# A change to a kernel

A Trainium2 kernel in raw Bass. Each change is traced through the code before it is run; then its result is given, and at the end why.

## The inputs

From the reference program:

~~~python
D_MODEL = 1024
BATCH = 1
SEQ = 512
DEPTH = 2
CTX_LEN = 256
GRID_W = 64
MIX_WIDTH = D_MODEL
RET_HEADS = 4
RET_WIDTH = MIX_WIDTH // 4
RET_DV = RET_WIDTH // RET_HEADS
RET_DK = RET_DV // 2
GLA_HEADS = 4
GLA_WIDTH = MIX_WIDTH // 4
GLA_DV = GLA_WIDTH // GLA_HEADS
GLA_DK = GLA_DV // 2
GLA_RANK = 16
GLA_TAU = 16.0
GQA_WIDTH = MIX_WIDTH - RET_WIDTH - GLA_WIDTH
GQA_HEAD_DIM = 64
GQA_HEADS = GQA_WIDTH // GQA_HEAD_DIM
GQA_KV_HEADS = 2
GQA_GROUP = GQA_HEADS // GQA_KV_HEADS
D_FF = 4 * D_MODEL
SCAN_CHUNK = 64
Q_BLOCK = 128
ROPE_BASE = 10000.0
NORM_EPS = 1e-6
IN_SPLIT_SIZES = (RET_HEADS * RET_DK, RET_HEADS * RET_DK, RET_WIDTH, RET_WIDTH,
                  GLA_HEADS * GLA_DK, GLA_HEADS * GLA_DK, GLA_WIDTH, GLA_WIDTH, 2 * GLA_RANK,
                  GQA_WIDTH, GQA_KV_HEADS * GQA_HEAD_DIM, GQA_KV_HEADS * GQA_HEAD_DIM)
IN_WIDTH = sum(IN_SPLIT_SIZES)
kernel_name = 'hybrid_ret_gla_gqa_prefix_dit_block'
_drawn_inputs = setup_inputs
def setup_inputs(seed: int = 0) -> dict:
    key = jax.random.key(seed)
    ks = jax.random.split(key, 20)
    nrm = lambda k, shape, s: jax.random.normal(k, shape, jnp.float32) * s
    ret_logit0 = jnp.asarray(np.log(2.0 ** (5.0 + np.arange(RET_HEADS)) - 1.0), dtype=jnp.float32)
    return {
        'x': nrm(ks[0], (BATCH, SEQ, D_MODEL), 1.0),
        'c': nrm(ks[1], (BATCH, D_MODEL), 1.0),
        'ctx': nrm(ks[2], (BATCH, CTX_LEN, D_MODEL), 1.0),
        'c_ctx': nrm(ks[3], (D_MODEL,), 1.0),
        'mod_w': nrm(ks[4], (DEPTH, D_MODEL, 6 * D_MODEL), 0.5 * D_MODEL ** -0.5),
        'mod_b': nrm(ks[5], (DEPTH, 6 * D_MODEL), 0.01),
        'attn_norm_g': 1.0 + nrm(ks[6], (DEPTH, D_MODEL), 0.05),
        'mlp_norm_g': 1.0 + nrm(ks[7], (DEPTH, D_MODEL), 0.05),
        'w_in': nrm(ks[8], (DEPTH, D_MODEL, IN_WIDTH), D_MODEL ** -0.5),
        'w_out': nrm(ks[9], (DEPTH, MIX_WIDTH, D_MODEL), MIX_WIDTH ** -0.5),
        'ret_decay_logit': ret_logit0 + nrm(ks[10], (DEPTH, 2, RET_HEADS), 0.01),
        'gla_gate_w': nrm(ks[11], (DEPTH, 2, GLA_RANK, GLA_HEADS * GLA_DK), GLA_RANK ** -0.5),
        'gla_gate_b': nrm(ks[12], (DEPTH, 2, GLA_HEADS * GLA_DK), 0.1),
        'qk_norm_g': 1.0 + nrm(ks[13], (DEPTH, 2, GQA_HEAD_DIM), 0.05),
        'mlp_w1': nrm(ks[14], (DEPTH, D_MODEL, D_FF), D_MODEL ** -0.5),
        'mlp_w2': nrm(ks[15], (DEPTH, D_FF, D_MODEL), D_FF ** -0.5),
        'final_norm_g': 1.0 + nrm(ks[16], (D_MODEL,), 0.05),
    }
def setup_inputs(seed=0):
    import zlib
    import numpy as np
    out = dict(_drawn_inputs(seed))
    spreads = {}
    factors = {'attn_norm_g': 2.922, 'gla_gate_b': 8.0, 'qk_norm_g': 8.0}
    for name, (base, spread) in spreads.items():
        noise = np.random.default_rng([zlib.crc32(name.encode()), seed]).standard_normal(out[name].shape)
        drawn = base * np.exp(spread * noise) if base else spread * noise
        out[name] = __import__('jax').numpy.asarray(drawn.astype(out[name].dtype))
    for name, factor in factors.items():
        out[name] = (out[name] * factor).astype(out[name].dtype)
    return out
~~~

## The kernel

This version passes the check below. Parts that the changes do not touch are left out, as marked.

~~~python
from contextlib import ExitStack
import concourse.bass as bass
from concourse import mybir
F32 = mybir.dt.float32
F32R = mybir.dt.float32r
ALU = mybir.AluOpType
ACT = mybir.ActivationFunctionType
AX = mybir.AxisListType
P = 128
D = 1024
KT = D // P
CTX, LAT = 256, 512
T = CTX + LAT
TT = T // P
DEPTH = 2
CH = 64
NCH = T // CH
FF = 4 * D
NFG = FF // D
EPS = 1e-6
RING = 4
SLAB = 256
DK, DV = 32, 64
HD = 64
HQ = 8
# ... lines 26 to 33 stand in the diff
COLS_FG = 16
COLS_L = 24
L_MODB, L_AG, L_MG, L_QG, L_KG, L_GB, L_RD, L_N = 0, 48, 56, 64, 65, 66, 68, 70
# ... lines 37 to 43 stand in the diff
        mixed.append(slab)
        take = 2 if s < 6 else 1
        mixed += rest[:take]
# ... lines 47 to 72 stand in the diff
        def sb(name, shape, dt=F32, stack=ctx):
            return stack.enter_context(nc.sbuf_tensor(name, shape, dt))
        sems = {}
        def sem(name):
            if name not in sems:
                sems[name] = ctx.enter_context(nc.semaphore(name))
            return sems[name]
        xT = sb("xT", [P, KT, T])
        raw = sb("raw", [P, RING, KT, SLAB])
# ... lines 82 to 88 stand in the diff
        modv = sb("modv", [P, DEPTH, N_MOD, 2])
        silu_c = sb("silu_c", [P, KT, 2])
# ... lines 91 to 96 stand in the diff
            nacc = sb("nacc", [P, T], F32, own)
            nrs = sb("nrs", [P, T], F32, own)
        s_diag = sb("s_diag", [P, 2, NCH, 2 * DV])
        mask_f, mask_b, ident, ones, blocks = (squares[:, i, :] for i in range(5))
        with ExitStack() as own:
            g2 = sb("g2", [P, 2, T], F32, own)
            bcum = sb("bcum", [P, 2, T], F32, own)
            q_dec = sb("q_dec", [P, 2, T], F32, own)
            k_dec = sb("k_dec", [P, 2, T], F32, own)
            k2T = sb("k2T", [P, 2, TT, P], F32, own)
# ... lines 107 to 112 stand in the diff
            qsq = sb("qsq", [P, 2, T], F32, own)
            qrs = sb("qrs", [P, 2, T], F32, own)
            k_dup = sb("k_dup", [P, 2, T], F32, own)
# ... lines 116 to 126 left out
        ret_q = sb("ret_q", [P, T])
        ret_k = sb("ret_k", [P, T])
        gla_q = sb("gla_q", [P, T])
        gla_k = sb("gla_k", [P, T])
        low = sb("low", [32, T])
        ret_v = sb("ret_v", [P, TT, 256])
        gla_v = sb("gla_v", [P, TT, 256])
        att_v = sb("att_v", [P, TT, P])
        att_k = sb("att_k", [P, T])
        y = sb("y", [P, 8, T])
        pair = [ctx.enter_context(nc.psum_tensor(f"pair{i}", [P, 1024], F32)) for i in range(4)]
        raw_ready = [sem(f"raw_ready{i}") for i in range(RING)]
        cols_ready, consts_ready, x_ready = sem("cols_ready"), sem("consts_ready"), sem("x_ready")
# ... lines 140 to 145 stand in the diff
        steps = {"dve": 0, "act": 0}
        def dve_link(ins):
            steps["dve"] += 1
            ins.then_inc(dve_step, 1)
            nc.vector.wait_ge(dve_step, steps["dve"])
        def act_link(ins):
            steps["act"] += 1
            ins.then_inc(act_step, 1)
            nc.scalar.wait_ge(act_step, steps["act"])
        def phase_w(phase):
            return sum(s[0] == "w" for s in phases[phase])
        def at(phase, j, i):
            n = first_slab[phase] + j
# ... lines 159 to 183 stand in the diff
                n = first_slab[phase] + j
# ... lines 185 to 202 stand in the diff
                    dst, src = dst[:, 0:KT * wd], d["w_in"][layer, :, KT * c0:KT * (c0 + wd)]
                elif item[1] == "out":
                    src = d["w_out"][layer, item[2]]
# ... lines 206 to 220 stand in the diff
                    with sp.Fori(0, repeats[p]) as i:
                        for j in range(len(phases[p])):
                            load(p, j, i)
                else:
                    for j in range(len(phases[p])):
# ... lines 226 to 233 stand in the diff
                sp.wait_ge(sem("out_ready"), k + 1)
                sp.dma_start(d["out"][:, k, :], nout[:, k % 2, :]).then_inc(sem(f"out_stored{k % 2}"), 16)
            sp.wait_ge(sem("out_stored0"), 16 * KT // 2)
            sp.wait_ge(sem("out_stored1"), 16 * KT // 2)
        @block.tensor
        def _(pe):
# ... lines 240 to 251 stand in the diff
                        last = mm(o, raw[:, slot, k, t * P:(t + 1) * P], silu_c[:, k, :], start=(k == 0), stop=(k == KT - 1))
                last.then_inc(mod_done, 1)
            def unit(phase, j, i, half, first):
                item = phases[phase][j]
                layer = int(phase[-1])
                _, _, u, _ = at(phase, j, i)
                u = u + half
                pe.wait_ge(w_lo_ready, u + 1)
                if not (phase == "in0" and j == 0):
                    pe.wait_ge(unit_evacuated, u - 1)
# ... lines 262 to 275 stand in the diff
                        if item[1] == "2":
                            pe.wait_ge(u_lo_ready, (KT * NFG * layer + k + 1) + KT * i)
                        else:
                            nh = KT * h_count[phase] + k + 1
                            pe.wait_ge(h_lo_ready, nh)
                    for n, (w, a) in enumerate(((w_hi, a_hi), (w_hi, a_lo), (w_lo, a_hi))):
                        for t0, width, c0 in spans(layer, item, half):
                            last = mm(out[0:m, c0:c0 + width], w[:, par, k, 0:m], a[:, k, t0:t0 + width],
# ... lines 284 to 296 stand in the diff
                    last = mm(pair[2][:, t0:t0 + width], ones, nacc[:, t0:t0 + width], start=True, stop=True)
                last.then_inc(sem("norm_sum_ready"), 1)
            def scans(layer, ty):
                S = lambda name: sem(f"{name}_{layer}_{ty}")
                v = (ret_v, gla_v)[ty]
                first = 0 if layer == 0 else CTX // P
                if ty == 1:
                    pe.wait_ge(unit_evacuated, 2 * first_w[f"in{layer}"] + 20)
# ... lines 305 to 372 left out
            def attention(layer):
# ... lines 374 to 429 left out
                for n in range(len(items)):
# ... lines 431 to 434 left out
                        weigh(n - 1)
                    if n >= 2 and (n - 2) % HQ == HQ - 1:
# ... lines 437 to 444 stand in the diff
                pe.wait_ge(unit_evacuated, 2 * first_w[f"in{layer}"] + 20)
                if layer == 0:
                    pe.wait_ge(mod_evacuated, first_m["out0"])
                scans(layer, 0)
                scans(layer, 1)
# ... lines 450 to 457 stand in the diff
            F = nc.scalar.activation
            def split_hi(phase, j, i, half):
                item = phases[phase][j]
                slot, ready, u, _ = at(phase, j, i)
                u = u + half
                act.wait_ge(raw_ready[slot], ready)
                if not (phase == "in0" and j == 0):
                    act.wait_ge(unit_done, u - 1)
                if units_of(item) == 1:
                    src = raw[:, slot].rearrange("p k c -> p (k c)")[:, 0:KT * 32].rearrange("p (k c) -> p k c", k=KT)
                    F(w_hi[:, 0, :, 0:32], src, ACT.Copy).then_inc(w_hi_ready, 2)
# ... lines 469 to 481 stand in the diff
                        cnt = (KT * NFG * layer + m + 1) + KT * i
                        _, _, u, _ = at(phase, j, i)
                        act.wait_ge(unit_done, u + half + 1)
                        full = u_full[:, half, t_from:]
                        if not (layer == 0 and m < 2):
                            act.wait_ge(u_lo_ready, cnt - 2)
                        F(full, pair[half][:, 0:T - t_from], ACT.Relu).then_inc(relu_ready, 1)
                        act.wait_ge(unit_evacuated, u + half + 1)
                        F(u_hi[:, m, t_from:], full, ACT.Copy).then_inc(u_hi_ready, 1)
            def norm(n, lat_only, final=False):
                t_from = CTX if lat_only else 0
                for k in range(KT):
# ... lines 494 to 496 left out
                    else:
                        act.wait_ge(unit_evacuated, units_before_norm[n] - KT + k + 1)
# ... lines 499 to 577 left out
            def root(S, n, t_from):
# ... lines 579 to 582 left out
                F(qrs[:, n % 2, t_from:], qrs[:, n % 2, t_from:], ACT.Exp, scale=-0.5).then_inc(S("qrs_ready"), 1)
            def split_y(layer):
                t_from = 0 if layer == 0 else CTX
# ... lines 586 to 595 stand in the diff
                scans(layer, 0)
                scans(layer, 1)
                attention(layer)
# ... lines 599 to 606 stand in the diff
            V = nc.vector
            shuffles = {w: [(p // (2 * w)) * 2 * w + (p % (2 * w) + w) % (2 * w) for p in range(32)] for w in (8, 16)}
            def split_lo(phase, j, i, half):
                item = phases[phase][j]
                slot, ready, u, _ = at(phase, j, i)
                u = u + half
                dve.wait_ge(raw_ready[slot], ready)
                if units_of(item) == 1:
                    dve.wait_ge(w_hi_ready, u + 2)
                    src = raw[:, slot].rearrange("p k c -> p (k c)")[:, 0:KT * 32].rearrange("p (k c) -> p k c", k=KT)
                    V.tensor_tensor(w_lo[:, 0, :, 0:32], src, w_hi[:, 0, :, 0:32].bitcast(F32),
                                    ALU.subtract).then_inc(w_lo_ready, 2)
                else:
                    dve.wait_ge(w_hi_ready, u + 1)
# ... lines 621 to 635 stand in the diff
                _, _, u, _ = at(phase, j, i)
                u = u + half
                ps = pair[half]
                sp = spans(layer, item, half)
                lat = len(sp) == 1
                if item[1] == "in":
                    if units_of(item) == 1:
                        dve.wait_ge(unit_done, u + 2)
                        V.tensor_copy(low[:], ps[0:32, 0:T]).then_inc(unit_evacuated, 2)
# ... lines 645 to 653 stand in the diff
                    return
                m = 2 * item[2] + half
                dve.wait_ge(unit_done, u + 1)
                t_from = CTX if lat else 0
                if item[1] == "1":
                    cnt = (KT * NFG * layer + m + 1) + KT * i
                    dve.wait_ge(relu_ready, cnt)
                    full = u_full[:, half, t_from:]
                    V.tensor_tensor(full, full, ps[:, 0:T - t_from], ALU.mult).then_inc(unit_evacuated, 1)
                    dve.wait_ge(u_hi_ready, cnt)
                    V.tensor_tensor(u_lo[:, m, t_from:], full, u_hi[:, m, t_from:].bitcast(F32),
                                    ALU.subtract).then_inc(u_lo_ready, 1)
                    return
                gt = (GT_A if item[1] == "out" else GT_M) + m
                for t0, t1, s in ([] if lat else [(0, CTX, 1)]) + [(CTX, T, 0)]:
                    c0 = t0 - t_from
                    last = V.scalar_tensor_tensor(out=xT[:, m, t0:t1], in0=ps[:, c0:c0 + t1 - t0],
# ... lines 671 to 680 stand in the diff
                base = COLS_L + L_N * l + L_MODB
                n = item[2] + (4 * i if phase == "mlp0" else 0)
                if phase == "mlp0":
                    out = modv[:, l].rearrange("p (n t) s -> p n (t s)", t=2)[:, bass.ds(n, 1), :].rearrange("p n (t s) -> p (n t) s", s=2)
                    bias = cols[:, base:base + N_MOD].rearrange("p (n t) -> p n t", t=2)[:, bass.ds(n, 1), :]
                    bias = bias.rearrange("p n (t s) -> p (n t) s", s=1)
                else:
                    out = modv[:, l, 2 * n:2 * n + 2, :]
# ... lines 689 to 708 stand in the diff
                l, sc = n // 2, (SC_A, SC_M)[n % 2]
# ... lines 710 to 714 left out
                for k in range(1, KT):
                    dve.wait_ge(sem("norm_sq_ready"), KT * n + k + 1)
                    a = nsq[:, 0, rows] if k == 1 else nacc[:, rows]
                    ins = V.tensor_tensor(nacc[:, rows], a, nsq[:, k % 2, rows], ALU.add)
                    ins.then_inc(sem("norm_sq_used"), 2 if k == 1 else 1)
# ... lines 720 to 760 left out
            def scans(layer, ty):
                S = lambda name: sem(f"{name}_{layer}_{ty}")
                t_from = 0 if layer == 0 else CTX
# ... lines 764 to 769 left out
                else:
                    gb = COLS_L + L_N * layer + L_GB
                    for dr in range(2):
                        dve.wait_ge(S("z_ready"), dr + 1)
                        dve_link(V.tensor_scalar(g2[:, dr], pair[2 + dr][:, 0:T], cols[:, gb + dr:gb + dr + 1], None, ALU.add))
                        V.scalar_tensor_tensor(out=bcum[:, dr], in0=g2[:, dr], scalar=-1.0, in1=g2[:, dr], op0=ALU.mult,
                                               op1=ALU.min).then_inc(S("negabs_ready"), 1)
                    for dr in range(2):
# ... lines 778 to 783 stand in the diff
                qs, ks = ((1.0, KSCALE), (KSCALE, 1.0))[ty]
                for dr in range(2):
# ... lines 786 to 792 left out
                    V.tensor_tensor(bcum[:, dr].rearrange("p (c i) -> p c i", i=CH),
                                    k_dec[:, dr].rearrange("p (c i) -> p c i", i=CH),
                                    decs[:, dr, :].rearrange("p (c i) -> p c i", i=1).to_broadcast([P, NCH, CH]),
                                    ALU.mult).then_inc(S("k2_ready"), 1)
                dve.wait_ge(S("k2T_in_psum"), 1)
                V.tensor_copy(k2T[:, 0].rearrange("p t c -> p (t c)"), pair[0][:, 0:T]).then_inc(S("k2T_ready0"), 1)
                for dr in range(2):
# ... lines 800 to 802 left out
                    for a, b in zip(path, path[1:]):
                        kv = pair[2 + dr][:, 512 * (a % 2) + DV * (a // 2):512 * (a % 2) + DV * (a // 2) + DV]
                        ins = V.scalar_tensor_tensor(out=state[:, dr, b, :], in0=state[:, dr, a, :],
# ... lines 806 to 894 left out
            def split_y(layer):
                t_from = 0 if layer == 0 else CTX
                for k in range(KT):
                    dve.wait_ge(h_hi_ready, (8, 32)[layer] + k + 1)
                    V.tensor_tensor(h_lo[:, k, t_from:], y[:, k, t_from:], h_hi[:, k, t_from:].bitcast(F32),
# ... lines 900 to 906 stand in the diff
                                              in1=cols[:, rd:rd + 2], op0=ALU.mult, op1=ALU.min)
# ... lines 908 to 911 left out
            V.tensor_tensor(silu_c[:], silu_c[:], cols[:, 0:16].rearrange("p (k s) -> p k s", s=2),
                            ALU.mult).then_inc(sem("silu_c_ready"), 1)
            dve.wait_ge(sem("lgam_softplus"), 1)
            for l in range(DEPTH):
                rd = COLS_L + L_N * l + L_RD
# ... lines 917 to 924 stand in the diff
                scans(layer, 0)
                scans(layer, 1)
                attention(layer)
                split_y(layer)
# ... lines 929 to 936 stand in the diff
            for layer in range(DEPTH):
# ... lines 938 to 943 stand in the diff
                        for h in range(4):
                            rows = slice(32 * h, 32 * h + 32)
                            nc.gpsimd.tensor_copy(s_diag[rows, dr, :, DV * (h % 2):DV * (h % 2) + DV],
                                                  state[rows, dr]).then_inc(sem(f"s_diag_ready_{layer}_{ty}"), 1)
def kernel(**inputs):
# ... lines 949 to 956 left out
    def slabs(w, groups):
# ... lines 958 to 962 left out
    arrays = {}
    arrays["xT"] = tiles(np.concatenate([a["ctx"][0], a["x"][0]], axis=0).T)
    arrays["mod_w"] = slabs(a["mod_w"], 1)[:, 0]
    arrays["w_out"] = slabs(a["w_out"], 1)[:, 0]
    w1 = a["mlp_w1"].reshape(DEPTH, D, NFG, D).transpose(0, 2, 1, 3)
    arrays["w_1"] = slabs(w1, 1)[:, :, 0].reshape(DEPTH * NFG, 4, P, KT * SLAB)
    arrays["w_2"] = slabs(a["mlp_w2"], NFG).reshape(DEPTH * NFG, 4, P, KT * SLAB)
    win = a["w_in"].reshape(DEPTH, KT, P, W_IN).transpose(0, 2, 1, 3)
    arrays["w_in"] = np.concatenate([win[..., c:c + w].reshape(DEPTH, P, KT * w) for c, w in W_IN_SLABS], axis=2)
    def col(v):
        return v.reshape(-1, P).T
    parts = [np.stack([col(a["c"][0]), col(a["c_ctx"])], axis=2).reshape(P, 2 * KT), col(a["final_norm_g"])]
    for l in range(DEPTH):
        parts += [col(a["mod_b"][l]), col(a["attn_norm_g"][l]), col(a["mlp_norm_g"][l]),
                  np.tile(a["qk_norm_g"][l, 0], 2)[:, None], np.tile(a["qk_norm_g"][l, 1], 2)[:, None],
# ... lines 978 to 993 left out
    arrays["rope"] = table
    i, j = np.meshgrid(np.arange(P), np.arange(P), indexing="xy")
# ... lines 996 to 1002 stand in the diff
    build(nc, drams)
    r = run(nc, [{f"in_{k}": v for k, v in arrays.items()}], core_ids=[0])
    return r.results[0]["out"].transpose(2, 1, 0).reshape(1, LAT, D)
~~~

## The check

Each version is built for the chip and then run in the instruction-level simulator with its race detector on. The run must end, and the outputs must be finite and agree with the reference within bounds. A version can fail by a data race, a semaphore race, a deadlock, NaN or inf, wrong values, a read of memory that it has not written, or a refusal by the build. The simulator fills memory that was never written with NaN and refuses most reads of bytes that still belong to an earlier tile.

## Change 1, to the kernel above

~~~diff
--- before.py
+++ after.py
@@ -26,8 +26,9 @@
 KSCALE = DK ** -0.5
 TAU = 16.0
 W_IN = 2336
-W_IN_SLABS = [(0, 256), (256, 256), (512, 256), (768, 256), (1024, 256), (1280, 256), (1536, 32),
-              (1568, 256), (1824, 256), (2080, 256)]
+W_IN_SLABS = [(256, 256), (0, 256), (512, 256), (1024, 256), (1536, 32), (768, 256), (1280, 256),
+              (2080, 256), (1568, 256), (1824, 256)]
+(RET_V, RET_QK, RET_G, GLA_V, GLA_LOW, GLA_QK, GLA_G, ATT_KV, ATT_Q01, ATT_Q23) = range(10)
 N_MOD = 6 * D // P
 SH_A, SC_A, GT_A, SH_M, SC_M, GT_M = (KT * i for i in range(6))
 COLS_C = 0
@@ -37,7 +38,7 @@
 def layer_program():
     win = [("w", "in", s) for s in range(len(W_IN_SLABS))]
     phases = {}
-    phases["start"] = [("m", 0, n) for n in range(8)]
+    phases["start"] = [("pm"[n % 2], 0, n) for n in range(8)]
     rest = [("m", 0, n) for n in range(8, 24)]
     mixed = []
     for s, slab in enumerate(win):
@@ -47,26 +48,54 @@
         rest = rest[take:]
     assert not rest
     phases["in0"] = mixed
-    mods = iter([("m", 1, n) for n in range(8)])
-    phases["out0"] = [("w", "out", 0), next(mods), next(mods), ("w", "out", 1), next(mods), next(mods), next(mods),
-                      next(mods), next(mods), ("w", "out", 2), ("w", "out", 3), next(mods)]
+    m = [("m", 1, n) for n in range(8)]
+    w = [("w", "out", s) for s in range(4)]
+    phases["out0"] = [w[0], m[0], m[1], w[1], m[2], m[3], m[4], m[5], m[6], w[2], w[3], m[7]]
     phases["mlp0"] = [("w", "1", 0), ("w", "1", 1), ("m", 1, 8), ("w", "1", 2), ("w", "1", 3), ("m", 1, 9),
                       ("w", "2", 0), ("w", "2", 1), ("m", 1, 10), ("w", "2", 2), ("w", "2", 3), ("m", 1, 11)]
     phases["in1"] = win
-    phases["out1"] = [("w", "out", s) for s in range(4)]
+    phases["out1"] = w
     phases["mlp1"] = [("w", "1", s) for s in range(4)] + [("w", "2", s) for s in range(4)]
     return phases
+def units_of(item):
+    return 1 if item[1:] == ("in", GLA_LOW) else 2
+def work_items(slabs):
+    out, waiting, values = [], [], []
+    made = 0
+    for j, item in enumerate(slabs):
+        if item[0] != "w":
+            waiting.append((item[0], j))
+            if j + 1 < len(slabs) and slabs[j + 1][0] != "w":
+                continue
+            at = [n for n, o in enumerate(out) if o[0] == "u"]
+            halves = [n for n in at if out[n][1] == out[at[-1]][1]] if at else []
+            if len(halves) == 2 and len(waiting) > 1:
+                out[halves[0] + 1:halves[0] + 1] = waiting[:len(waiting) // 2]
+                out += waiting[len(waiting) // 2:]
+            else:
+                out += waiting
+            waiting = []
+            continue
+        for half in range(units_of(item)):
+            out.append(("u", j, half))
+            if values:
+                out.append(("t", values.pop()))
+            if item[1] == "in" and (item[2] in (RET_V, GLA_V) or (item[2], half) == (ATT_KV, 1)):
+                values.append(made)
+                made += 1
+    return out
 def build(nc, d):
     phases = layer_program()
     order = ["start", "in0", "out0", "mlp0", "in1", "out1", "mlp1"]
     repeats = {p: NFG if p.startswith("mlp") else 1 for p in order}
     first_slab, first_w, first_m = {}, {}, {}
     ns = nw = nm = 0
+    is_mod = lambda s: s[0] != "w"
     for p in order:
         first_slab[p], first_w[p], first_m[p] = ns, nw, nm
         ns += repeats[p] * len(phases[p])
         nw += repeats[p] * sum(s[0] == "w" for s in phases[p])
-        nm += repeats[p] * sum(s[0] == "m" for s in phases[p])
+        nm += repeats[p] * sum(is_mod(s) for s in phases[p])
     flat = [s[0] for p in order for _ in range(repeats[p]) for s in phases[p]]
     ctx = ExitStack()
     with ctx:
@@ -82,7 +111,6 @@
         w_hi = sb("w_hi", [P, 2, KT, P], F32R)
         w_lo = sb("w_lo", [P, 2, KT, P], F32R)
         rope = sb("rope", [P, 4, LAT])
-        scan_mask = sb("scan_mask", [P, T])
         squares = sb("squares", [P, 5, P])
         cols = sb("cols", [P, COLS_L + DEPTH * L_N])
         gate_w = sb("gate_w", [32, DEPTH, 2, P])
@@ -91,6 +119,7 @@
         gain = sb("gain", [P, KT, 2])
         lgam = sb("lgam", [P, DEPTH, 2])
         small = sb("small", [P, 64])
+        mod_acc = sb("mod_acc", [P, 2, SLAB])
         decs = sb("decs", [P, 2, NCH])
         with ExitStack() as own:
             nsq = sb("nsq", [P, 2, T], F32, own)
@@ -107,6 +136,7 @@
             state = sb("state", [P, 2, NCH, DV], F32, own)
             probs = sb("probs", [P, 2, 2, P], F32, own)
             ptmp = sb("ptmp", [P, 2, 2, P], F32, own)
+            scan_mask = sb("scan_mask", [P, T], F32, own)
         with ExitStack() as own:
             rope_sw = sb("rope_sw", [P, LAT], F32, own)
             rope_t = sb("rope_t", [P, LAT], F32, own)
@@ -140,6 +170,7 @@
         w_hi_ready, w_lo_ready = sem("w_hi_ready"), sem("w_lo_ready")
         unit_done, unit_evacuated = sem("unit_done"), sem("unit_evacuated")
         mod_done, mod_evacuated = sem("mod_done"), sem("mod_evacuated")
+        mod_acc_ready, mod_acc_step = sem("mod_acc_ready"), sem("mod_acc_step")
         h_hi_ready, h_lo_ready = sem("h_hi_ready"), sem("h_lo_ready")
         relu_ready, u_hi_ready, u_lo_ready = sem("relu_ready"), sem("u_hi_ready"), sem("u_lo_ready")
         dve_step, act_step = sem("dve_step"), sem("act_step")
@@ -159,25 +190,44 @@
             per = len(phases[phase])
             kinds = [s[0] for s in phases[phase]]
             assert repeats[phase] == 1 or per % RING == 0
-            w = first_w[phase] + kinds[:j].count("w") + i * kinds.count("w")
-            m = first_m[phase] + kinds[:j].count("m") + i * kinds.count("m")
+            per_w = kinds.count("w")
+            w = first_w[phase] + kinds[:j].count("w") + i * per_w
+            m = first_m[phase] + j - kinds[:j].count("w") + i * (per - per_w)
             return n % RING, 16 * (n // RING + 1) + 16 * (per // RING) * i, 2 * w, m
         units_before_norm = {1: 2 * first_w["mlp0"], 2: 2 * first_w["in1"], 3: 2 * first_w["mlp1"],
                              4: 2 * (first_w["mlp1"] + 8 * NFG)}
         def cuts(t_from):
             return ((t_from, 512 - t_from), (512, T - 512))
-        def units_of(item):
-            return 1 if item[1:] == ("in", 6) else 2
         def spans(layer, item, half):
             if layer == 1 and not (item[1] == "in" and (item[2], half) in CTX_UNITS):
                 return [(CTX, LAT, 0)]
             return [(0, 512, 0), (512, 256, 512)]
-        CTX_UNITS = {(0, 1), (1, 0), (1, 1), (3, 1), (4, 0), (4, 1), (6, 0), (9, 0), (9, 1)}
-        TOKEN_MAJOR = {(1, 0), (1, 1), (4, 0), (4, 1), (9, 1)}
+        CTX_UNITS = {(RET_V, 0), (RET_V, 1), (RET_QK, 1), (GLA_V, 0), (GLA_V, 1), (GLA_QK, 1), (GLA_LOW, 0), (ATT_KV, 0),
+                     (ATT_KV, 1)}
+        value_place = [4, 5, 6, 7, 7]
+        turned = [ret_v[:, :, 0:P], ret_v[:, :, P:2 * P], gla_v[:, :, 0:P], gla_v[:, :, P:2 * P], att_v[:]]
+        work = {p: work_items(phases[p]) for p in order}
+        def m_by_dve(m, phase, j, i):
+            return m - 4 if phase != "start" else j // 2
+        def split_next(split, phase, n, i):
+            later = [o for o in work[phase][n + 1:] if o[0] == "u"]
+            if later:
+                split(phase, later[0][1], i, later[0][2])
+            elif repeats[phase] > 1 and not (isinstance(i, int) and i == repeats[phase] - 1):
+                split(phase, 0, i + 1, 0)
+            elif order.index(phase) + 1 < len(order):
+                split(order[order.index(phase) + 1], 0, 0, 0)
+        def value_unit(layer, n):
+            p = f"in{layer}"
+            j = phases[p].index(("w", "in", (RET_V, RET_V, GLA_V, GLA_V, ATT_KV)[n]))
+            return at(p, j, 0)[2] + (0, 1, 0, 1, 1)[n]
+        def mod_number(phase, j):
+            return j - [s[0] for s in phases[phase]][:j].count("w")
         block = ctx.enter_context(nc.Block())
         @block.sync
         def _(sp):
             sp.dma_start(cols[:], d["cols"]).then_inc(cols_ready, 16)
+            sp.dma_start(squares[:], d["squares"]).then_inc(cols_ready, 16)
             def load(phase, j, i):
                 item = phases[phase][j]
                 slot, _, _, _ = at(phase, j, i)
@@ -185,18 +235,19 @@
                 if n >= RING:
                     before = flat[:n - RING + 1]
                     per = len(phases[phase])
-                    for r in range(1, repeats[phase]):
-                        now, nxt = flat[:n + (r - 1) * per - RING + 1], flat[:n + r * per - RING + 1]
-                        assert nxt.count("w") - now.count("w") == phase_w(phase), "slab pattern changes into the loop"
+                    step = {kind: 0 for kind in "wmp"}
                     if repeats[phase] > 1:
-                        later = flat[:n + len(phases[phase]) - RING + 1]
-                        dw, dm = later.count("w") - before.count("w"), later.count("m") - before.count("m")
-                    else:
-                        dw = dm = 0
-                    split_by, used_by = 2 * before.count("w") + 2 * dw * i, before.count("m") + dm * i
+                        for r in range(1, repeats[phase]):
+                            now, nxt = flat[:n + (r - 1) * per - RING + 1], flat[:n + r * per - RING + 1]
+                            found = {kind: nxt.count(kind) - now.count(kind) for kind in "wmp"}
+                            assert r == 1 or found == step, "the slab pattern changes into the loop"
+                            step = found
+                    waits = [(sm, each * before.count(kind) - less + each * step[kind] * i)
+                             for sm, each, less, kind in ((mod_done, 2, 1, "p"), (mod_acc_ready, 1, 0, "m"),
+                                                          (w_lo_ready, 2, 0, "w")) if before.count(kind)]
                 layer = int(phase[-1]) if phase != "start" else 0
                 dst = raw[:, slot].rearrange("p k c -> p (k c)")
-                if item[0] == "m":
+                if item[0] != "w":
                     src = d["mod_w"][item[1], item[2] + (4 * i if phase == "mlp0" else 0)]
                 elif item[1] == "in":
                     c0, wd = W_IN_SLABS[item[2]]
@@ -206,15 +257,13 @@
                 else:
                     src = d["w_" + item[1]][layer * NFG + i, item[2]]
                 if repeats[phase] > 1:
-                    sp.compute_val(split_by)
-                    if dm:
-                        sp.compute_val(used_by)
+                    for _, value in waits:
+                        if not isinstance(value, int):
+                            sp.compute_val(value)
                     sp.compute_val(src.offset * 4)
                 if n >= RING:
-                    if before.count("m"):
-                        sp.wait_ge(mod_done, used_by)
-                    if before.count("w"):
-                        sp.wait_ge(w_lo_ready, split_by)
+                    for sm, value in waits:
+                        sp.wait_ge(sm, value)
                 sp.dma_start(dst, src).then_inc(raw_ready[slot], 16)
             for p in order:
                 if repeats[p] > 1:
@@ -226,8 +275,6 @@
                         load(p, j, 0)
                         if p == "start" and j == 3:
                             sp.dma_start(xT[:], d["xT"]).then_inc(x_ready, 16)
-                            sp.dma_start(squares[:], d["squares"]).then_inc(consts_ready, 16)
-                            sp.dma_start(scan_mask[:], d["scan_mask"]).then_inc(consts_ready, 16)
                             sp.dma_start(gate_w[:], d["gate_w"]).then_inc(consts_ready, 16)
                             sp.dma_start(rope[:], d["rope"]).then_inc(consts_ready, 16)
             for k in range(KT):
@@ -240,12 +287,22 @@
             mm = nc.tensor.matmul
             def mod_slab(phase, j, i):
                 slot, ready, _, m = at(phase, j, i)
+                kind = phases[phase][j][0]
                 if phase == "start" and j == 0:
                     pe.wait_ge(sem("silu_c_ready"), 1)
-                pe.wait_ge(raw_ready[slot], ready)
+                if kind == "p":
+                    pe.wait_ge(raw_ready[slot], ready)
                 if phase != "start" or j >= 2:
                     pe.wait_ge(mod_evacuated, m - 1)
-                par = (first_m[phase] + [s[0] for s in phases[phase]][:j].count("m")) % 2
+                par = (first_m[phase] + mod_number(phase, j)) % 2
+                if kind == "m":
+                    pe.wait_ge(mod_acc_ready, m_by_dve(m, phase, j, i) + 1)
+                    for t in range(2):
+                        for s in range(2):
+                            last = mm(pair[3][:, 512 * par + 2 * t + s:512 * par + 2 * t + s + 1],
+                                      mod_acc[:, s, t * P:(t + 1) * P], ones[:, 0:1], start=True, stop=True)
+                    last.then_inc(mod_done, 1)
+                    return
                 for t in range(2):
                     o = pair[3][:, 512 * par + 2 * t:512 * par + 2 * t + 2]
                     for k in range(KT):
@@ -262,14 +319,6 @@
                 par = half
                 out = pair[par]
                 a_hi, a_lo = (u_hi, u_lo) if item[1] == "2" else (h_hi, h_lo)
-                if item[1] == "in" and (item[2], half) in TOKEN_MAJOR:
-                    for t in range(TT):
-                        for k in range(KT):
-                            for n, (a, w) in enumerate(((a_hi, w_hi), (a_hi, w_lo), (a_lo, w_hi))):
-                                last = mm(out[:, t * P:(t + 1) * P], a[:, k, t * P:(t + 1) * P], w[:, par, k, :],
-                                          start=(k == 0 and n == 0), stop=(k == KT - 1 and n == 2))
-                    last.then_inc(unit_done, 1)
-                    return
                 m = 32 if units_of(item) == 1 else P
                 for k in range(KT):
                     if first:
@@ -284,13 +333,22 @@
                                       start=(k == 0 and n == 0), stop=(k == KT - 1 and n == 2))
                 last.then_inc(unit_done, 2 if units_of(item) == 1 else 1)
             h_count = {"in0": 0, "out0": 1, "mlp0": 2, "in1": 3, "out1": 4, "mlp1": 5}
+            def turn_values(layer, n):
+                u_made = value_unit(layer, n)
+                pe.wait_ge(unit_evacuated, u_made + 1)
+                if n or layer:
+                    pe.wait_ge(sem("values_copied"), 5 * layer + n)
+                for t in range(TT):
+                    last = nc.tensor.transpose(pair[2][:, t * P:(t + 1) * P], y[:, value_place[n], t * P:(t + 1) * P], ident)
+                last.then_inc(sem("values_turned"), 1)
             def products(phase, i=0):
-                for j, item in enumerate(phases[phase]):
-                    if item[0] == "m":
+                for kind, j, *half in work[phase]:
+                    if kind == "t":
+                        turn_values(int(phase[-1]), j)
+                    elif kind == "u":
+                        unit(phase, j, i, half[0], half[0] == 0 and phases[phase][j][2] == 0)
+                    else:
                         mod_slab(phase, j, i)
-                    else:
-                        for half in range(units_of(item)):
-                            unit(phase, j, i, half, half == 0 and (item[2] == 0))
             def norm_sum(n):
                 pe.wait_ge(sem("norm_sq_used"), KT * (n + 1))
                 for t0, width in cuts(CTX if n >= 3 else 0):
@@ -437,8 +495,9 @@
                         turn_back((n - 2) // HQ)
                 weigh(len(items) - 1)
                 turn_back(len(items) // HQ - 1)
+            pe.wait_ge(cols_ready, 32)
             products("start")
-            pe.wait_ge(consts_ready, 64)
+            pe.wait_ge(consts_ready, 32)
             norm_sum(0)
             for layer in range(DEPTH):
                 products(f"in{layer}")
@@ -450,8 +509,9 @@
                 attention(layer)
                 products(f"out{layer}")
                 norm_sum(2 * layer + 1)
-                with pe.Fori(0, NFG) as i:
+                with pe.Fori(0, NFG - 1) as i:
                     products(f"mlp{layer}", i)
+                products(f"mlp{layer}", NFG - 1)
                 norm_sum(2 * layer + 2)
         @block.scalar
         def _(act):
@@ -469,13 +529,18 @@
                 else:
                     F(w_hi[:, half], raw[:, slot, :, half * P:(half + 1) * P], ACT.Copy).then_inc(w_hi_ready, 1)
             def run(phase, i=0):
-                ul = [(j, half) for j, item in enumerate(phases[phase]) if item[0] == "w" for half in range(units_of(item))]
-                layer = int(phase[-1])
-                t_from = 0 if layer == 0 else CTX
-                split_hi(phase, *ul[0][:1], i, 0)
-                for n, (j, half) in enumerate(ul):
-                    if n + 1 < len(ul):
-                        split_hi(phase, ul[n + 1][0], i, ul[n + 1][1])
+                t_from = 0 if phase.endswith("0") else CTX
+                layer = int(phase[-1]) if phase != "start" else 0
+                for n, (kind, j, *half) in enumerate(work[phase]):
+                    if kind == "t":
+                        act.wait_ge(sem("values_turned"), 5 * layer + j + 1)
+                        F(turned[j], pair[2][:, 0:T].rearrange("p (t c) -> p t c", t=TT), ACT.Copy).then_inc(
+                            sem("values_copied"), 1)
+                        continue
+                    if kind != "u":
+                        continue
+                    half = half[0]
+                    split_next(split_hi, phase, n, i)
                     item = phases[phase][j]
                     if item[1] == "1":
                         m = 2 * item[2] + half
@@ -586,10 +651,12 @@
                 act.wait_ge(sem(f"y_att_ready_{layer}"), (TT, LAT // P)[layer])
                 for k in range(KT):
                     F(h_hi[:, k, t_from:], y[:, k, t_from:], ACT.Copy).then_inc(h_hi_ready, 1)
+            nc.scalar.preload_act_table_set("natural_log_exp_and_others")
             act.wait_ge(sem("ln_first"), 1)
             act_link(F(lgam[:, :, :], small[:, 0:4].rearrange("p (l d) -> p l d", l=2), ACT.Exp))
             F(lgam[:, :, :], lgam[:, :, :], ACT.Ln, bias=1.0).then_inc(sem("lgam_softplus"), 1)
             F(silu_c[:], cols[:, 0:16].rearrange("p (k s) -> p k s", s=2), ACT.Exp, scale=-1.0).then_inc(sem("exp_c_ready"), 1)
+            split_hi("in0", 0, 0, 0)
             norm(0, False)
             for layer in range(DEPTH):
                 run(f"in{layer}")
@@ -599,8 +666,9 @@
                 split_y(layer)
                 run(f"out{layer}")
                 norm(2 * layer + 1, layer == 1)
-                with act.Fori(0, NFG) as i:
+                with act.Fori(0, NFG - 1) as i:
                     run(f"mlp{layer}", i)
+                run(f"mlp{layer}", NFG - 1)
                 norm(2 * layer + 2, layer == 1, final=(layer == 1))
         @block.vector
         def _(dve):
@@ -621,15 +689,11 @@
                     V.tensor_tensor(w_lo[:, half], raw[:, slot, :, half * P:(half + 1) * P], w_hi[:, half].bitcast(F32),
                                     ALU.subtract).then_inc(w_lo_ready, 1)
             def in_target(s, half):
-                if s in (1, 4):
-                    return (ret_v if s == 1 else gla_v)[:, :, half * P:(half + 1) * P]
-                if s == 9:
-                    return att_k[:] if half == 0 else att_v[:]
-                if s in (2, 5):
-                    return y[:, (0 if s == 2 else 2) + half]
-                if s in (7, 8):
-                    return y[:, 4 + 2 * (s - 7) + half]
-                return {0: (ret_q, ret_k), 3: (gla_q, gla_k)}[s][half][:]
+                if s == ATT_KV:
+                    return att_k[:] if half == 0 else y[:, value_place[4]]
+                if s in (RET_QK, GLA_QK):
+                    return {RET_QK: (ret_q, ret_k), GLA_QK: (gla_q, gla_k)}[s][half][:]
+                return y[:, {RET_V: 4, GLA_V: 6, RET_G: 0, GLA_G: 2, ATT_Q01: 4, ATT_Q23: 6}[s] + half]
             def evacuate(phase, j, i, half):
                 item = phases[phase][j]
                 layer = int(phase[-1])
@@ -645,9 +709,10 @@
                         return
                     dve.wait_ge(unit_done, u + 1)
                     dst = in_target(item[2], half)
-                    if (item[2], half) in TOKEN_MAJOR:
-                        V.tensor_copy(dst, ps[:, 0:T].rearrange("p (t c) -> p t c", t=TT)).then_inc(unit_evacuated, 1)
-                    elif lat:
+                    if item[2] in (ATT_KV, ATT_Q01, ATT_Q23):
+                        turned_by_now = {ATT_KV: 4, ATT_Q01: 4, ATT_Q23: 5}[item[2]]
+                        dve.wait_ge(sem("values_turned"), 5 * layer + turned_by_now)
+                    if lat:
                         V.tensor_copy(dst[:, CTX:T], ps[:, 0:LAT]).then_inc(unit_evacuated, 1)
                     else:
                         V.tensor_copy(dst, ps[:, 0:T]).then_inc(unit_evacuated, 1)
@@ -671,10 +736,30 @@
                                                   scalar=modv[:, layer, gt, s:s + 1], in1=xT[:, m, t0:t1],
                                                   op0=ALU.mult, op1=ALU.add)
                 last.then_inc(unit_evacuated, 1)
+            def sum_mod(phase, j, i):
+                slot, ready, _, m = at(phase, j, i)
+                dm = m_by_dve(m, phase, j, i)
+                if phase == "start" and j == 1:
+                    dve.wait_ge(sem("silu_c_ready"), 1)
+                else:
+                    dve.wait_ge(mod_done, m)
+                dve.wait_ge(raw_ready[slot], ready)
+                for k in range(KT):
+                    for s in range(2):
+                        a = mod_acc[:, s, :]
+                        if k == 0:
+                            ins = V.tensor_scalar(a, raw[:, slot, k, :], silu_c[:, k, s:s + 1], None, ALU.mult)
+                        else:
+                            dve.wait_ge(mod_acc_step, 2 * (KT - 1) * dm + 2 * (k - 1) + s + 1)
+                            ins = V.scalar_tensor_tensor(out=a, in0=raw[:, slot, k, :], scalar=silu_c[:, k, s:s + 1],
+                                                         in1=a, op0=ALU.mult, op1=ALU.add)
+                        if k < KT - 1:
+                            ins.then_inc(mod_acc_step, 1)
+                ins.then_inc(mod_acc_ready, 1)
             def evacuate_mod(phase, j, i):
                 item = phases[phase][j]
                 _, _, _, m = at(phase, j, i)
-                par = (first_m[phase] + [s[0] for s in phases[phase]][:j].count("m")) % 2
+                par = (first_m[phase] + mod_number(phase, j)) % 2
                 dve.wait_ge(mod_done, m + 1)
                 l = item[1]
                 ps = pair[3][:, 512 * par:512 * par + 4].rearrange("p (t s) -> p t s", s=2)
@@ -689,20 +774,26 @@
                     bias = cols[:, base + 2 * n:base + 2 * n + 2].rearrange("p (t s) -> p t s", s=1)
                 V.tensor_tensor(out, ps, bias.to_broadcast([P, 2, 2]), ALU.add).then_inc(mod_evacuated, 1)
             def run(phase, i=0):
-                items = phases[phase]
-                seq = []
-                for j, item in enumerate(items):
-                    seq += [("m", j, 0)] if item[0] == "m" else [("w", j, h) for h in range(units_of(item))]
-                ul = [s for s in seq if s[0] == "w"]
-                if ul:
-                    split_lo(phase, ul[0][1], i, 0)
-                for n, (kind, j, half) in enumerate(seq):
-                    if n + 1 < len(seq) and seq[n + 1][0] == "w":
-                        split_lo(phase, seq[n + 1][1], i, seq[n + 1][2])
-                    if kind == "w":
-                        evacuate(phase, j, i, half)
-                    else:
-                        evacuate_mod(phase, j, i)
+                todo = None
+                items = work[phase]
+                for n, (kind, j, *half) in enumerate(items):
+                    if kind == "u":
+                        split_next(split_lo, phase, n, i)
+                        if n + 1 < len(items) and items[n + 1][0] == "m":
+                            if todo is not None:
+                                evacuate_mod(phase, todo, i)
+                            sum_mod(phase, items[n + 1][1], i)
+                            todo = items[n + 1][1]
+                        evacuate(phase, j, i, half[0])
+                    elif kind in "mp":
+                        if todo != j:
+                            if todo is not None:
+                                evacuate_mod(phase, todo, i)
+                            if kind == "m":
+                                sum_mod(phase, j, i)
+                            todo = j
+                if todo is not None:
+                    evacuate_mod(phase, todo, i)
             def norm(n, lat_only, final=False):
                 t_from = CTX if lat_only else 0
                 rows = slice(t_from, T)
@@ -778,6 +869,8 @@
                         dve.wait_ge(S("softplus_ready"), dr + 1)
                         dve_link(V.scalar_tensor_tensor(out=g2[:, dr], in0=g2[:, dr], scalar=0.0, in1=bcum[:, dr],
                                                         op0=ALU.min, op1=ALU.subtract))
+                if ty == 0:
+                    dve.wait_ge(sem("scan_mask_ready"), layer + 1)
                 V.tensor_tensor_scan(bcum[:, 0], scan_mask[:], g2[:, 0], 0.0, ALU.mult, ALU.add).then_inc(S("bcum_ready"), 1)
                 V.tensor_tensor_scan(bcum[:, 1, ::-1], scan_mask[:], g2[:, 1, ::-1], 0.0, ALU.mult,
                                      ALU.add).then_inc(S("bcum_ready"), 1)
@@ -900,7 +993,7 @@
                                     ALU.subtract).then_inc(h_lo_ready, 1)
             V.memset(small[:], 0.0).then_inc(sem("small_clear"), 1)
             dve.wait_ge(sem("small_clear"), 1)
-            dve.wait_ge(cols_ready, 16)
+            dve.wait_ge(cols_ready, 32)
             for l in range(DEPTH):
                 rd = COLS_L + L_N * l + L_RD
                 last = V.scalar_tensor_tensor(out=small[:, 2 * l:2 * l + 2], in0=cols[:, rd:rd + 2], scalar=-1.0,
@@ -917,8 +1010,9 @@
                 dve_link(V.scalar_tensor_tensor(out=lgam[:, l, :], in0=cols[:, rd:rd + 2], scalar=0.0, in1=lgam[:, l, :],
                                                 op0=ALU.min, op1=ALU.subtract))
             run("start")
+            split_lo("in0", 0, 0, 0)
             norm(0, False)
-            dve.wait_ge(consts_ready, 64)
+            dve.wait_ge(consts_ready, 32)
             for layer in range(DEPTH):
                 run(f"in{layer}")
                 dve.wait_ge(unit_evacuated, 2 * first_w[f"in{layer}"] + 20)
@@ -929,8 +1023,9 @@
                 dve.wait_ge(mod_evacuated, (24, 48)[layer])
                 run(f"out{layer}")
                 norm(2 * layer + 1, layer == 1)
-                with dve.Fori(0, NFG) as i:
+                with dve.Fori(0, NFG - 1) as i:
                     run(f"mlp{layer}", i)
+                run(f"mlp{layer}", NFG - 1)
                 norm(2 * layer + 2, layer == 1, final=(layer == 1))
         @block.gpsimd
         def _(pool):
@@ -938,6 +1033,10 @@
                 pool.wait_ge(h_lo_ready, (KT, 4 * KT)[layer])
                 nc.gpsimd.memset(s_diag[:], 0.0).then_inc(sem("s_diag_clear"), 1)
                 pool.wait_ge(sem("s_diag_clear"), layer + 1)
+                pool.wait_ge(unit_done, at(f"in{layer}", len(phases[f"in{layer}"]) - 1, 0)[2] + 2)
+                nc.gpsimd.memset(scan_mask[:], 1.0).then_inc(sem("scan_mask_filled"), 1)
+                pool.wait_ge(sem("scan_mask_filled"), layer + 1)
+                nc.gpsimd.memset(scan_mask.rearrange("p (c i) -> p c i", i=CH)[:, :, 0], 0.0).then_inc(sem("scan_mask_ready"), 1)
                 for ty in range(2):
                     for dr in range(2):
                         pool.wait_ge(sem(f"state_ready_{layer}_{ty}"), dr + 1)
@@ -996,7 +1095,6 @@
     same = i // CH == j // CH
     arrays["squares"] = np.ascontiguousarray(np.stack(
         [same & (j <= i), same & (j > i), i == j, np.ones((P, P)), (i // 64 == j // 64) / 64.0], axis=1).astype(f))
-    arrays["scan_mask"] = np.ascontiguousarray(np.tile((np.arange(T) % CH != 0).astype(f), (P, 1)))
     nc = bacc.Bacc("TRN2", target_bir_lowering=False, num_devices=1)
     drams = {k: nc.dram_tensor(f"in_{k}", v.shape, mybir.dt.float32, kind="ExternalInput").ap() for k, v in arrays.items()}
     drams["out"] = nc.dram_tensor("out", (P, KT, LAT), mybir.dt.float32, kind="ExternalOutput").ap()
~~~

### Trace

1. Hunks in order.
 - `W_IN_SLABS` reordered and slab names added.
 - `start` alternates "p" and "m" slabs; `units_of` moved; `work_items` added; `is_mod` counts both kinds.
 - `scan_mask` moved into the scan overlay; `mod_acc` (2 KiB) added; semaphores `mod_acc_ready`, `mod_acc_step`.
 - `at`, `CTX_UNITS`, `value_place`, `turned`, `split_next`, `value_unit`.
 - SP: `squares` on `cols_ready`, ring waits rebuilt, `scan_mask` DMA removed.
 - PE: "m" slabs summed through `ones`; token-major path replaced by `turn_values` into `pair[2]`; last MLP trip peeled.
 - ACT: copies of turned values, splits across phases, table preload.
 - DVE: `in_target`, `sum_mod`, new `run`, scan-mask wait.
 - Pool: builds `scan_mask`. Host: `scan_mask` array removed.

2. Work order. In `in0` the slabs sit at 0 RET_V, 1-2 m, 3 RET_QK, 4-5 m, 6 RET_G, 7-8 m, 9 GLA_V, 10-11 m, 12 LOW, 13-14 m, 15 GLA_QK, and so on to 25. Work begins RET_V h0, m, RET_V h1, t0, m, RET_QK h0, m, t1, h1, m. Around the narrow slab it is GLA_V h1, t2, m, LOW, t3, m, m, GLA_QK h0.

3. Can the ring deadlock? Slab n waits for all slabs up to n-4. At LOW, DVE splits slab 15, which needs slabs through 11; the m at 11 is summed before LOW. In `out0`, w2 (index 9) is split at w1 h1 and needs index 5, namely m3, summed before it. In `mlp0`, w1_2 (index 3) needs the previous trip's m at 11, summed at that trip's last unit. The waits close: a "p" with ordinal c is mod 2(c-1), so `mod_done` must be 2c-1, which is `each * before.count(kind) - less`.

4. `sum_mod` counts. Each sum makes 14 `mod_acc_step` increments. For dm=0, k=1 s=0 waits 1, k=1 s=1 waits 2, k=2 s=0 waits 3, and k=7 s=1 waits 14. The next sum starts at base 14. `m_by_dve` gives 0,1,2,3 in `start`, then m=8 gives 4. Reuse of `mod_acc` is held by `dve.wait_ge(mod_done, m)`. PE's `mod_acc[:, s, t * P:(t + 1) * P]` against `ones[:, 0:1]` sums over partitions into column 2t+s, as the evacuation expects. `ones` has landed by `pe.wait_ge(cols_ready, 32)`. The operands are fp32 SBUF into PSUM, one column each.

5. Could DVE and PE block each other over mods? At a unit followed by m, DVE waits for the previous mod, which precedes that unit on PE and needs its own sum and earlier mods and units evacuated, done already. PE's new mod then waits only for the sum, issued before that evacuation. No cycle.

6. Values. V units are evacuated to y rows 4 to 7, then transposed to `pair[2]` after `pe.wait_ge(unit_evacuated, u_made + 1)`. Rewriting `pair[2]` waits `values_copied`. ATT_KV half 1 reuses row 7, last used by value 3, and waits turned count 4; ATT_Q23 rewrites row 7 after count 5. Before t4, PE itself has waited four copies, which cover `ret_v` and `gla_v`. Value 4's copy precedes ACT's scan work; the lines of PE's first scan write to `pair[2]` are left out. The Trainium skill describes ScalarE's queue as strict FIFO, but the link from there to PE cannot be closed on printed lines.

7. `scan_mask`. Pool waits `unit_done` at the final unit plus 2, that is 2*first_w+20, so PE has finished with the phase's operands. It fills with 1.0, waits, zeroes column 0 of each chunk, and DVE waits `scan_mask_ready` at layer+1. This reproduces `np.arange(T) % CH != 0` for both scan directions exactly as before. Space shrinks by the old 3072 bytes outside the overlay and grows 2048 for `mod_acc`; what the overlay shares its bytes with is not fully printed.

8. Cross-phase splits. For the unit after LOW, u = u_low+2, so ACT waits `unit_done` at u_low+1, met only when LOW adds 2. LOW's weights were split one unit earlier, so PE reaches it. At the last symbolic MLP trip, i = 2, `split(phase, 0, i + 1, 0)` prepares the peeled trip 3, and that trip prepares the next phase. These close.

9. The slab reorder against DRAM. Does the host layout still match the SP address? SP does `c0, wd = W_IN_SLABS[item[2]]` and reads `d["w_in"][layer, :, KT * c0:KT * (c0 + wd)]`, so its offset is the original column. The host does `np.concatenate([win[..., c:c + w]... for c, w in W_IN_SLABS], axis=2)`, so blocks lie in list order. Before, the list was ascending with no gaps and the two agreed. Now the block starts, in units of KT, are:
 - RET_V 0, RET_QK 256, RET_G 512, GLA_V 768, LOW 1024;
 - GLA_QK 1056, GLA_G 1312, ATT_KV 1568, ATT_Q01 1824, ATT_Q23 2080.
 SP reads RET_V at 256, which holds RET_QK; RET_QK at 0, which holds RET_V; GLA_V at 1024, which holds LOW and most of GLA_QK with its k blocks misaligned; LOW at 1536, inside GLA_G; ATT_KV at 2080, which holds ATT_Q23. Only RET_G at 512 is right.

10. Could another printed line undo this? The host concatenation is outside the diff, and the only host hunk removes `scan_mask`. `in_target` uses the new names as if each slab held its own columns: RET_V goes to y rows 4 and 5, RET_QK to `ret_q` and `ret_k`. Nothing compensates. All reads stay inside 0 to 2336 times KT and cover loaded weights, so no bounds or unwritten-memory failure arises.

11. Size of the error. The wrong columns come from the same normal distribution with the same scale, so projections remain of ordinary size and gates pass through the same log-sigmoid; overflow is not indicated. Retention queries become retention values and attention keys become queries in both layers, which moves the residual well beyond rounding.

12. Weighing. The ring, mod and transpose protocols close where printed; the left-out scan and attention lines leave a small doubt about races. The address mismatch of step 9 is certain on every schedule. The forecast is that the run ends with finite outputs that disagree with the reference.

Verdict before the run: it gives wrong values (chance of passing: 4 in 100).

### Result

The version deadlocked.

~~~text
DeadlockException: Deadlock detected!
simulate(): machine quiescent with 76 timeline(s) still parked — deadlock:
  core 0 I-10905: parked on SemWait { wait: SyncWait { sync_type: semaphore, id: 245, ant_name: Some("scan_mask_ready"), wait_mode: sem_ge_imm, wait_value: Some(1), wait_reg: None }, receive_overhead_ns: 7 }
  core 0 I-14206: parked on SemWait { wait: SyncWait { sync_type: semaphore, id: 109, ant_name: Some("unit_done"), wait_mode: sem_ge_imm, wait_value: Some(22), wait_reg: None }, receive_overhead_ns: 35 }
[cut]
~~~

## Trying a fix

The first printed line is DVE's wait `dve.wait_ge(sem("scan_mask_ready"), layer + 1)` in layer 0, value 1. The second, `unit_done` at 22, is Pool's wait before it builds that mask; the rest of the message is cut. `in0` ends with an "m" slab at index 25. `at` counts the 10 "w" slabs before it and gives u = 20, so u + 2 asks for 22. PE's `in0` units end at 20, LOW adding 2, and `out0` follows the scans that need the mask. In `in1` the last slab is a "w", so the same line asks for the right total. Step 7 recounted only that case. Pool needs `2 * first_w[...] + 20`, the form the other engines use. Step 9's layout slip, hidden by the deadlock, is mended in the host's concatenation, because SP's address uses original columns.

~~~diff
--- before.py
+++ after.py
@@ -1034,5 +1034,5 @@
                 nc.gpsimd.memset(s_diag[:], 0.0).then_inc(sem("s_diag_clear"), 1)
                 pool.wait_ge(sem("s_diag_clear"), layer + 1)
-                pool.wait_ge(unit_done, at(f"in{layer}", len(phases[f"in{layer}"]) - 1, 0)[2] + 2)
+                pool.wait_ge(unit_done, 2 * first_w[f"in{layer}"] + 20)
                 nc.gpsimd.memset(scan_mask[:], 1.0).then_inc(sem("scan_mask_filled"), 1)
                 pool.wait_ge(sem("scan_mask_filled"), layer + 1)
@@ -1068,5 +1068,5 @@
     arrays["w_2"] = slabs(a["mlp_w2"], NFG).reshape(DEPTH * NFG, 4, P, KT * SLAB)
     win = a["w_in"].reshape(DEPTH, KT, P, W_IN).transpose(0, 2, 1, 3)
-    arrays["w_in"] = np.concatenate([win[..., c:c + w].reshape(DEPTH, P, KT * w) for c, w in W_IN_SLABS], axis=2)
+    arrays["w_in"] = np.concatenate([win[..., c:c + w].reshape(DEPTH, P, KT * w) for c, w in sorted(W_IN_SLABS)], axis=2)
     def col(v):
         return v.reshape(-1, P).T
~~~

PE reaches 20 in layer 0 without the mask, so Pool fills it and DVE goes on; layer 1's count is unchanged. The wait still follows every weight unit of the phase, so the overlay is free. Sorting restores ascending blocks without gaps, and each slab then starts at `KT * c0`. No space or semaphore is added. The left-out scan lines may still hide a race on `pair[2]` or the overlay, which leaves a moderate doubt. Chance of passing: 84 in 100.

The patched version passed the check.

The pass confirms that Pool's wait closes in both layers and that the `w_in` layout agrees with SP's address. The two hunks were run together, so neither is proven alone, and the patched version was not run on a chip. The patch cures both faults and gives up neither overlap nor any part of the change: Pool still waits for the phase's last weight unit. The layout could also be mended in SP's source address.

## Why change 1 failed

The rule comes from the code: a `wait_ge` ends only if enough increments can happen without what the waiter issues after the wait. Before the change `scan_mask` came by DMA, with no Pool wait. The second rule: SP's offset must be where the host puts the block, which ascending `W_IN_SLABS` ensured. A chip would hang too: the Trainium skill, "Debugging Trainium Hangs", names unsatisfiable semaphore waits.

The trace in hindsight. Step 7 went wrong: "Pool waits `unit_done` at the final unit plus 2, that is 2*first_w+20". It assumed that the phase's last slab is a weight slab. `take = 2 if s < 6 else 1` puts at least one "m" after every slab of `in0`, and step 2 itself had run the list to index 25. Putting j = 25 into `at` would have shown the excess over what the 19 units can give, before the run.

Step 8's splits into the next phase, followed one unit further, would have shown that `w_lo_ready` stops at 21 until the scans finish, so `out0` cannot supply the missing count.

Steps 9 and 10 found a true second fault, the host order of `w_in`, which the patched version mends with `sorted(W_IN_SLABS)`. The deadlock came first; the wrong values alone were not run. Step 12's forecast that the run ends was therefore false.

To carry over. When a wait is computed from an index such as the last item of a phase, evaluate it for every phase, mixed ones included, and compare it with the increments possible before the waiter releases the others.
